# A change to a kernel

A Trainium2 kernel in raw Bass. Each change is traced through the code before it is run; then its result is given, and at the end why.

## The inputs

From the reference program:

~~~python
D_MODEL = 1024
BATCH = 1
SEQ = 256
DEPTH = 1
DEC_BATCH = 1
DEC_SEQ = 1024
PAST_LEN = 128
H_RET = 4
DK_RET = 128
DV_RET = 128
RET_CHUNK = 128
H_HG = 4
DK_HG = 128
DV_HG = 128
HG_CHUNK = 64
N_EXPERTS = 16
CAPACITY_FACTOR = 2
D_EXPERT = 2048
ROPE_BASE = 10000.0
NORM_EPS = 1e-6
RET_QK = H_RET * DK_RET
RET_V = H_RET * DV_RET
HG_K = H_HG * DK_HG
HG_V = H_HG * DV_HG
COL_SIZES = [RET_QK, RET_QK, RET_V, RET_V, HG_K, HG_V, HG_K, HG_K, HG_V, D_MODEL, D_MODEL]
D_IN = int(sum(COL_SIZES))
kernel_name = "hybrid_bidir_retention_hgrn2_ec_moe"
_drawn_inputs = setup_inputs
def setup_inputs(seed: int = 0) -> dict:
    key = jax.random.key(seed)
    ks = jax.random.split(key, 24)
    nrm = lambda k, shape, scale: jax.random.normal(k, shape, jnp.float32) * scale
    gain = lambda k, shape: 1.0 + 0.01 * jax.random.normal(k, shape, jnp.float32)
    L, D = DEPTH, D_MODEL
    return {
        "x_prompt": nrm(ks[0], (BATCH, SEQ, D), 1.0),
        "x_sample": nrm(ks[1], (DEC_BATCH, DEC_SEQ, D), 1.0),
        "c_prompt": nrm(ks[2], (BATCH, D), 1.0),
        "c_sample": nrm(ks[3], (DEC_BATCH, D), 1.0),
        "w_ada": nrm(ks[4], (L, D, 6 * D), 0.5 * D ** -0.5),
        "b_ada": nrm(ks[5], (L, 6 * D), 0.01),
        "g_pre1": gain(ks[6], (L, D)),
        "g_post1": gain(ks[7], (L, D)),
        "w_in": nrm(ks[8], (L, D, D_IN), D ** -0.5),
        "gn_ret": gain(ks[9], (L, RET_V)),
        "gn_hg": gain(ks[10], (L, HG_V)),
        "lb_logits": nrm(ks[11], (L + 1, HG_K), 0.5),
        "w_br_ret": nrm(ks[12], (L, RET_V, D), RET_V ** -0.5),
        "w_br_hg": nrm(ks[13], (L, HG_V, D), HG_V ** -0.5),
        "w_out": nrm(ks[14], (L, D, D), D ** -0.5),
        "g_pre2": gain(ks[15], (L, D)),
        "g_post2": gain(ks[16], (L, D)),
        "w_router": nrm(ks[17], (L, D, N_EXPERTS), D ** -0.5),
        "w_gate": nrm(ks[18], (L, N_EXPERTS, D, D_EXPERT), D ** -0.5),
        "w_up": nrm(ks[19], (L, N_EXPERTS, D, D_EXPERT), D ** -0.5),
        "w_down": nrm(ks[20], (L, N_EXPERTS, D_EXPERT, D), D_EXPERT ** -0.5),
    }
def setup_inputs(seed=0):
    import zlib
    import numpy as np
    out = dict(_drawn_inputs(seed))
    spreads = {}
    factors = {'g_pre1': 2.843,
     'g_post1': 3.163,
     'gn_ret': 6.272,
     'gn_hg': 5.029,
     'g_pre2': 2.682,
     'g_post2': 8.0}
    for name, (base, spread) in spreads.items():
        noise = np.random.default_rng([zlib.crc32(name.encode()), seed]).standard_normal(out[name].shape)
        drawn = base * np.exp(spread * noise) if base else spread * noise
        out[name] = __import__('jax').numpy.asarray(drawn.astype(out[name].dtype))
    for name, factor in factors.items():
        out[name] = (out[name] * factor).astype(out[name].dtype)
    return out
~~~

## The kernel

This version passes the check below. Parts that the changes do not touch are left out, as marked.

~~~python
from contextlib import ExitStack
import numpy as np
import concourse.bass as bass
from concourse import mybir
F32 = mybir.dt.float32
F32R = mybir.dt.float32r
U32 = mybir.dt.uint32
U8 = mybir.dt.uint8
ALU = mybir.AluOpType
ACT = mybir.ActivationFunctionType
AX_X = mybir.AxisListType.X
P = 128
D = 1024
KC = D // P
SEQS = (256, 1024)
NTOK = sum(SEQS)
NT = NTOK // P
TILE_GROUP = [0 if t < SEQS[0] // P else 1 for t in range(NT)]
FIRST_TILE = [TILE_GROUP.index(g) for g in range(2)]
# ... lines 20 to 25 left out
HIGH_BITS = 0xFFFFF000
LOG_FORGET_MIN = -20.0
NE = 16
DE = 2048
CAPS = tuple(2 * s // NE for s in SEQS)
# ... lines 31 to 36 stand in the diff
    inv = (f(1.0) / (f(10000.0) ** (np.arange(half, dtype=f) / f(half)))).astype(f)
    ang = np.arange(SEQS[1], dtype=f)[:, None] * inv[None, :]
    cs = np.stack([np.cos(ang), np.sin(ang)], 1).astype(f)
    rot = cs.reshape(SEQS[1] // P, P, 2, half).transpose(1, 0, 2, 3)
    pos = np.arange(P, dtype=np.float64)
# ... lines 42 to 56 left out
    leaves = np.stack([leaf & (j <= i), leaf & (j >= i)], 1).astype(f)
    return {
        "ident": np.eye(P, dtype=f),
        "flip": np.ascontiguousarray(np.eye(P, dtype=f)[::-1]),
        "rot": np.ascontiguousarray(rot),
# ... lines 62 to 67 stand in the diff
        sb = lambda n, s, d=F32: ctx.enter_context(nc.sbuf_tensor(n, s, d))
        sems = []
        def sem(n):
            sems.append(ctx.enter_context(nc.semaphore("m_" + n)))
            return sems[-1]
        W = 256
        PER = D // W
        NJ = 6 * PER
# ... lines 76 to 97 left out
        ps_x = [ctx.enter_context(nc.psum_tensor(f"ps_x{i}", [P, 512], F32)) for i in range(4)]
        s_c, s_bias, s_small, s_masks = sem("c"), sem("bias"), sem("small"), sem("masks")
# ... lines 100 to 102 left out
        s_cols, s_ss, s_var, s_rstd, s_xn = sem("cols"), sem("ss"), sem("var"), sem("rstd"), sem("xn")
        s_xt, s_xact, s_xdve = sem("xt"), sem("xact"), sem("xdve")
        s_rows, s_lb, s_gstore, s_head = sem("rows"), sem("lb"), sem("gstore"), sem("head")
# ... lines 106 to 111 left out
        def evacuate(eng, u):
            tl, hf = divmod(u, 2)
            g = TILE_GROUP[tl]
            eng.wait_ge(s_xt, u + 1)
            for c in range(4):
                cc = 4 * hf + c
                dst, src = t.hT[:, cc, tl * P:(tl + 1) * P], ps_x[u % 4][:, c * P:(c + 1) * P]
                a, b = t.scale1[:, cc, g:g + 1], t.shift1[:, cc, g:g + 1]
                if u % 2 == 0:
                    ins = eng.activation(dst, src, ACT.Identity, scale=a, bias=b)
                else:
                    ins = eng.tensor_scalar(dst, src, a, b, ALU.mult, ALU.add)
            ins.then_inc(s_xact if u % 2 == 0 else s_xdve, 1)
# ... lines 125 to 127 left out
        def _(sp):
# ... lines 129 to 132 left out
            with nc.allow_non_contiguous_dma(reason="vectors into columns, once"):
# ... lines 134 to 137 left out
                sp.dma_start(mod[:], t.b_ada.to_broadcast([2, 6 * D])).then_inc(s_bias, 16)
# ... lines 139 to 149 left out
            for j in range(NW, NJ):
                load_w(j)
                i = (j - NW) // 2
                if (j - NW) % 2 == 0 and i < NX:
                    g = TILE_GROUP[2 * i]
                    rows = (t.x_prompt, t.x_sample)[g][0].rearrange("(t p) d -> p t d", p=P)
# ... lines 156 to 172 left out
        def _(pe):
# ... lines 174 to 188 left out
            def turn(u):
                tl, hf = divmod(u, 2)
# ... lines 191 to 302 left out
def phase_heads(nc, t):
    with ExitStack() as ctx:
        sb = lambda n, s, d=F32: ctx.enter_context(nc.sbuf_tensor(n, s, d))
        psum = lambda n: ctx.enter_context(nc.psum_tensor(n, [P, 512], F32))
        names = []
        def sem(n):
            names.append(ctx.enter_context(nc.semaphore("h_" + n)))
            return names[-1]
        w, rot, masks, leaves, ones = t.w_head, t.rot, t.masks, t.leaves, t.ones
        ret_c = sb("ret_c", [P, 388])
        cols = sb("cols", [P, 4])
# ... lines 314 to 339 left out
        NS = 4
        ps_s = [psum(f"ps_s{i}") for i in range(NS)]
        ps_t = [psum(f"ps_t{i}") for i in range(2)]
# ... lines 343 to 356 left out
        s_prob, s_state, s_y, s_ycopy = sem("prob"), sem("state"), sem("y"), sem("ycopy")
        s_rec, s_sqrt, s_norm, s_out = sem("rec"), sem("sqrt"), sem("norm"), sem("out")
        s_cols = sem("cols")
        s_rq = sem("rq")
        units = [("ff", b) for b in range(3)] + [("fb", b) for b in range(3)] + [("q", b) for b in range(3)]
        NF = len(units)
# ... lines 363 to 871 left out
    pe.matmul(out, w_high, x_high, start=start, stop=False)
    pe.matmul(out, w_high, x_low, start=False, stop=False)
    return pe.matmul(out, w_low, x_high, start=False, stop=stop)
# ... lines 875 to 879 left out
        sb = lambda n, s, d=F32: ctx.enter_context(nc.sbuf_tensor(n, s, d))
        sem = lambda n: ctx.enter_context(nc.semaphore("z_" + n))
        w_z = sb("w_z", [P, 2, 2, KC, P])
        w_high, w_low = (sb(n, [P, 2, 2, KC, P], F32R) for n in ("w_high", "w_low"))
# ... lines 884 to 887 left out
        s_mm, s_sig = sem("mm"), sem("sig")
        s_store = [sem(f"store{i}") for i in range(2)]
        s_cut, s_high, s_low = sem("cut"), sem("high"), sem("low")
# ... lines 891 to 1008 left out
def phase_merge(nc, t):
    with ExitStack() as ctx:
        sb = lambda n, s, d=F32: ctx.enter_context(nc.sbuf_tensor(n, s, d))
        sem = lambda n: ctx.enter_context(nc.semaphore("g_" + n))
        yT, w_br = t.yT, t.w_br
# ... lines 1014 to 1019 left out
        s_cut, s_high, s_low = sem("cut"), sem("high"), sem("low")
        w_out_v = t.w_out[0].rearrange("(c p) n -> c p n", p=P)
        ps = [[ctx.enter_context(nc.psum_tensor(f"ps_g{i}{k}", [P, 512], F32)) for k in range(2)] for i in range(2)]
        s_mm, s_free, s_part, s_add = (sem(n) for n in ("mm", "free", "part", "add"))
# ... lines 1024 to 1107 left out
def phase_residual(nc, t):
    with ExitStack() as ctx:
        sb = lambda n, s, d=F32: ctx.enter_context(nc.sbuf_tensor(n, s, d))
        sem = lambda n: ctx.enter_context(nc.semaphore("r_" + n))
        psum = lambda n: ctx.enter_context(nc.psum_tensor(n, [P, 512], F32))
        w_r, gate = t.w_r, t.gate1
# ... lines 1114 to 1126 left out
        ps_t = [psum(f"ps_rt{i}") for i in range(2)]
# ... lines 1128 to 1133 left out
        xs = [t.x_prompt[0], t.x_sample[0]]
# ... lines 1135 to 1170 left out
        def _(pe):
            def out(tl):
                if tl >= 2:
                    pe.wait_ge(s["scaled"], tl - 1)
                pe.wait_ge(s["mhigh"], tl + 1)
                pe.wait_ge(s["mlow"], tl + 1)
                for hf in range(2):
                    sl = slice(hf * 512, (hf + 1) * 512)
                    for c in range(KC):
                        mm = split_products(pe, ps_o[tl % 2][hf][:], m_high[:, tl % 2, c], m_low[:, tl % 2, c],
                                            t.w_out_high[:, c, sl], t.w_out_low[:, c, sl], c == 0, c == KC - 1)
                mm.then_inc(s["o"], 1)
# ... lines 1183 to 1212 left out
            for g, (o, m) in enumerate(TGRP):
                bank = [ps_o[0][0], ps_o[0][1], ps_o[1][0]][g]
# ... lines 1215 to 1218 left out
        def _(act):
            def squares(tl):
                act.wait_ge(s["o"], tl + 1)
                for hf in range(2):
                    ins = act.activation(junk[:, hf * 512:(hf + 1) * 512], ps_o[tl % 2][hf][:], ACT.Square,
# ... lines 1224 to 1238 left out
            def modulate(tl):
# ... lines 1240 to 1243 left out
                for c in range(4):
                    ins = act.activation(h2T[:, tl % 2, c], ps_t[0][:, c * P:(c + 1) * P], ACT.Identity,
                                         scale=t.scale2[:, c, g:g + 1], bias=t.shift2[:, c, g:g + 1])
                ins.then_inc(s["ta"], 1)
            def high(tl):
                act.wait_ge(s["cut"], tl + 1)
                if tl >= 2:
                    act.wait_ge(s["o"], tl - 1)
                act.activation(m_high[:, tl % 2], cut[:, tl % 2], ACT.Copy).then_inc(s["mhigh"], 1)
# ... lines 1253 to 1267 left out
        def _(dve):
            def split(tl):
# ... lines 1270 to 1276 left out
                dve.tensor_tensor(m_low[:, tl % 2], raw, cut[:, tl % 2], ALU.subtract).then_inc(s["mlow"], 1)
# ... lines 1278 to 1286 left out
            def scaled(tl):
# ... lines 1288 to 1292 left out
                for hf in range(2):
                    sl = slice(hf * 512, (hf + 1) * 512)
                    ins = dve.scalar_tensor_tensor(out=x1[:, tl % 3, sl], in0=ps_o[tl % 2][hf][:],
# ... lines 1296 to 1298 left out
                dve.sem_inc(s["scaled"], 1)
            def modulate(tl):
# ... lines 1301 to 1304 left out
                for c in range(4):
                    ins = dve.tensor_scalar(h2T[:, tl % 2, 4 + c], ps_t[1][:, c * P:(c + 1) * P],
                                            t.scale2[:, 4 + c, g:g + 1], t.shift2[:, 4 + c, g:g + 1], ALU.mult, ALU.add)
                ins.then_inc(s["tv"], 1)
            def logits(tl):
                dve.wait_ge(s["l"], tl + 1)
                dve.tensor_copy(lgT[:, tl * P:(tl + 1) * P], ps_l[tl % 2][0:NE, 0:P]).then_inc(s["lc"], 1)
# ... lines 1312 to 1330 left out
            dve.tensor_tensor(lg[:], lp, mx[:].unsqueeze(2).to_broadcast([P, NT, NE]), ALU.subtract).then_inc(s["sm"], 1)
# ... lines 1332 to 1334 left out
            dve.reciprocal(mx[:], mx[:])
            dve.drain()
            dve.tensor_tensor(lg[:], lg[:], mx[:].unsqueeze(2).to_broadcast([P, NT, NE]), ALU.mult).then_inc(s["aff"], 1)
            for g, (o, m) in enumerate(BLKS):
# ... lines 1339 to 1348 stand in the diff
        sem = lambda n: ctx.enter_context(nc.semaphore("c_" + n))
        CS, CP = CAPS[1], CAPS[0]
        HALF = SEQS[1] // 2
        R = 3 * NE
        aff = sb("aff", [R, HALF])
        best = sb("best", [R, CS])
# ... lines 1355 to 1360 stand in the diff
        ps = ctx.enter_context(nc.psum_tensor("ps_c", [P, 512], F32))
        ps_b = ctx.enter_context(nc.psum_tensor("ps_cb", [P, 512], F32))
        s_a, s_flip, s_f, s_t, s_cols, s_b = (sem(n) for n in ("a", "flip", "f", "t", "cols", "b"))
        block = ctx.enter_context(nc.Block())
        @block.sync
        def _(sp):
            for h in range(2):
                o = SEQS[0] + h * HALF
# ... lines 1369 to 1378 stand in the diff
            for k in range(0, CS, 8):
                v = best[:, k:k + 8]
                dve.max(out=v, in_=aff[:])
                dve.drain()
                dve.max_index(out=found[:, k:k + 8], in_max=v, in_values=aff[:])
                dve.match_replace(out=aff[:], in_to_replace=v, in_values=aff[:], imm_value=-1.0)
                dve.drain()
            dve.tensor_copy(foundf[:], found[:])
            dve.drain()
            dve.sem_inc(s_f, 1)
# ... lines 1389 to 1398 stand in the diff
            dve.tensor_tensor(t.gate_s[:, 0:NE], a, b, ALU.max)
            dve.tensor_tensor(place[:], a_at, b_at, ALU.subtract)
            dve.drain()
            dve.tensor_scalar(place[:], place[:], float(-HALF), None, ALU.add)
            dve.drain()
            dve.tensor_tensor(place[:], place[:], first[:], ALU.mult)
# ... lines 1405 to 1632 stand in the diff
        sem = lambda n: ctx.enter_context(nc.semaphore("o_" + n))
        moe = sb("moe", [P, NT, D])
        x1, gate = t.x1_sb, t.gate2
        junk = sb("junk_o", [P, D])
        ss = sb("ss_o", [P, NT])
        s_ss, s_var, s_std, s_moe, s_y, s_st = (sem(n) for n in ("ss", "var", "std", "moe", "y", "st"))
# ... lines 1639 to 1642 left out
        def _(sp):
            for k in range(NT // 2):
                sl = slice(2 * k, 2 * k + 2)
                sp.dma_start(moe[:, sl], t.moe_dram.rearrange("(t p) d -> p t d", p=P)[:, sl]).then_inc(s_m[k], 16)
            for tl in range(NT):
                g = TILE_GROUP[tl]
                o = (tl - FIRST_TILE[g]) * P
                sp.wait_ge(s_y, tl + 1)
# ... lines 1651 to 1665 left out
        def _(dve):
# ... lines 1667 to 1673 left out
            for tl in range(NT):
# ... lines 1675 to 1677 left out
                dve.scalar_tensor_tensor(out=moe[:, tl], in0=moe[:, tl], scalar=ss[:, tl:tl + 1],
                                         in1=gate[:, TILE_GROUP[tl]], op0=ALU.mult, op1=ALU.mult).then_inc(s_moe, 1)
        @block.gpsimd
        def _(pool):
            for tl in range(NT):
                pool.wait_ge(s_moe, tl + 1)
                pool.tensor_tensor(x1[:, tl], x1[:, tl], moe[:, tl], ALU.add).then_inc(s_y, 1)
class Tensors:
    pass
def build_program(nc, ins, outs):
    t = Tensors()
    t.x_prompt, t.x_sample, t.c_prompt, t.c_sample = (ins["x_prompt"], ins["x_sample"], ins["c_prompt"], ins["c_sample"])
    t.w_ada, t.b_ada, t.g_pre1, t.g_post1 = (ins["w_ada"], ins["b_ada"], ins["g_pre1"], ins["g_post1"])
    t.w_in, t.gn_ret, t.gn_hg, t.lb_logits = (ins["w_in"], ins["gn_ret"], ins["gn_hg"], ins["lb_logits"])
# ... lines 1692 to 1698 stand in the diff
    t.yT_dram = scratch("yT_dram", (2, HEADS, P, NTOK))
    t.sig_dram = scratch("sig_dram", (KC, P, 2, NTOK))
    t.x1_dram = scratch("x1_dram", (NTOK, D))
# ... lines 1702 to 1709 stand in the diff
        t.scale1, t.shift1 = sb("scale1", [P, KC, 2]), sb("shift1", [P, KC, 2])
        t.scale2, t.shift2 = sb("scale2", [P, KC, 2]), sb("shift2", [P, KC, 2])
        t.head_cols = sb("head_cols", [P, HEADS, 4])
        with ExitStack() as mix:
            t.hT = mix.enter_context(nc.sbuf_tensor("hT", [P, KC, NTOK], F32))
# ... lines 1715 to 1724 left out
            t.w_br = mix.enter_context(nc.sbuf_tensor("w_br", [P, 2, 2, HEADS, P], F32))
            t.w_br_v = [w[0].rearrange("(h p) (o x) -> o p h x", p=P, o=KC) for w in (t.w_br_ret, t.w_br_hg)]
            t.s_branch = mix.enter_context(nc.semaphore("branch"))
            t.s_branch1 = mix.enter_context(nc.semaphore("branch1"))
            phase_branch_gates(nc, t)
            t.mergedT = mix.enter_context(nc.sbuf_tensor("mergedT", [P, KC, NTOK], F32))
            t.w_out_high, t.w_out_low = (mix.enter_context(nc.sbuf_tensor(n, [P, KC, D], F32R))
                                         for n in ("w_out_high", "w_out_low"))
            t.w_r = mix.enter_context(nc.sbuf_tensor("w_r", [P, KC, NE], F32))
            t.gate1 = mix.enter_context(nc.sbuf_tensor("gate1", [P, 2, D], F32))
# ... lines 1735 to 1746 stand in the diff
        "gn_hg", "lb_logits", "w_br_ret", "w_br_hg", "w_out", "g_pre2", "g_post2", "w_router", "w_gate", "w_up", "w_down"]
def kernel(**inputs):
    import concourse.bacc as _bacc
    from concourse.bass_utils import run_bass_kernel_spmd as _run
    nc = _bacc.Bacc("TRN2", target_bir_lowering=False, num_devices=1)
    arrays, ins, outs = {}, {}, {}
    for prefix, group in (("in_", {n: inputs[n] for n in _INS}), ("const_", shape_constants())):
        for name, a in group.items():
# ... lines 1755 to 1757 left out
            ins[key] = nc.dram_tensor(prefix + name, a.shape, mybir.dt.from_np(a.dtype), kind="ExternalInput").ap()
    for name, s in (("y_prompt", SEQS[0]), ("y_sample", SEQS[1])):
        outs[name] = nc.dram_tensor("out_" + name, (1, s, D), F32, kind="ExternalOutput").ap()
# ... lines 1761 to 1763 left out
~~~

## The check

Each version is built for the chip and then run in the instruction-level simulator with its race detector on. The run must end, and the outputs must be finite and agree with the reference within bounds. A version can fail by a data race, a semaphore race, a deadlock, NaN or inf, wrong values, a read of memory that it has not written, or a refusal by the build. The simulator fills memory that was never written with NaN and refuses most reads of bytes that still belong to an earlier tile.

## Change 1, to the kernel above

~~~diff
--- before.py
+++ after.py
@@ -31,6 +31,8 @@
 CAPT = sum(CAPS)
 BLKS = [(0, 512), (512, 512), (1024, 256)]
 TGRP = [(0, 4), (4, 4), (8, 2)]
+FB_N = DE // 512
+NBLK = NE * FB_N
 def shape_constants():
     f = np.float32
     half = 64
@@ -62,6 +64,7 @@
         "ret": ret,
         "masks": np.ascontiguousarray(np.stack(masks, 1).astype(f)),
         "leaves": np.ascontiguousarray(leaves),
+        "quarter": (np.arange(P) // 32).astype(f).reshape(P, 1),
     }
 def phase_modulation(nc, t):
     with ExitStack() as ctx:
@@ -1339,10 +1342,29 @@
                 bank = [ps_o[0][0], ps_o[0][1], ps_o[1][0]][g]
                 dve.wait_ge(s["at"], g + 1)
                 dve.tensor_copy(affT[:, o:o + m], bank[0:NE, 0:m]).then_inc(s["done"], 1)
-def expert_load(eng, t, ring, slot, e, j, sem):
-    eng.dma_start(ring[:, slot, 0:8].rearrange("p k f -> p k f"), t.w_gate_v[e][:, j]).then_inc(sem, 16)
-    eng.dma_start(ring[:, slot, 8:16], t.w_up_v[e][:, j]).then_inc(sem, 16)
-    eng.dma_start(ring[:, slot, 16:24].rearrange("p (c k) f -> p c (k f)", c=2), t.w_down_v[e][:, j]).then_inc(sem, 16)
+def weight_pieces():
+    order = []
+    for b in range(NBLK + 1):
+        if b < NBLK:
+            order += [("gu", b, i) for i in range(4)]
+        if b >= 1:
+            order += [("d", b - 1, i) for i in range(2)]
+    return order
+PIECES_W = weight_pieces()
+NPW = len(PIECES_W)
+RAW = 10
+SPLIT = 4
+def load_piece(sp, t, s):
+    kind, b, i = PIECES_W[s]
+    e, fb = divmod(b, FB_N)
+    slot = t.ring[:, s % RAW]
+    if kind == "gu":
+        halves = [v[e, fb][:, 2 * i:2 * i + 2] for v in (t.w_gate_v, t.w_up_v)]
+    else:
+        halves = [t.w_down_v[e, fb][:, 2 * i + k:2 * i + k + 1] for k in range(2)]
+    for h, src in enumerate(halves):
+        dst = slot[:, h * 1024:(h + 1) * 1024].rearrange("p (c f) -> p c f", c=src.shape[1])
+        sp.dma_start(dst, src).then_inc(t.s_ring[s % RAW], 16)
 def phase_choice(nc, t):
     with ExitStack() as ctx:
         sb = lambda n, s, d=F32: ctx.enter_context(nc.sbuf_tensor(n, s, d))
@@ -1355,6 +1377,9 @@
         found = sb("found", [R, CS], U32)
         foundf = sb("foundf", [R, CS])
         flip = sb("flip", [P, P])
+        quarter = sb("quarter", [P, 1])
+        four = sb("four", [P, 2, NE])
+        four_ident = sb("four_ident", [CP, P])
         cols = sb("cols_c", [P, 2, R])
         first = sb("first", [P, NE])
         place = sb("place", [P, NE])
@@ -1369,10 +1394,13 @@
                 sp.dma_start(aff[h * NE:(h + 1) * NE], t.aff_dram[:, o:o + HALF]).then_inc(s_a, 16)
             sp.dma_start(aff[2 * NE:R, 0:SEQS[0]], t.aff_dram[:, 0:SEQS[0]]).then_inc(s_a, 16)
             sp.dma_start(flip[:], t.c_flip).then_inc(s_flip, 16)
-            for j in range(4):
-                expert_load(sp, t, t.ring, j, 0, j, t.s_ring[j])
+            sp.dma_start(quarter[:], t.c_quarter).then_inc(s_flip, 16)
+            for j in range(RAW):
+                load_piece(sp, t, j)
         @block.vector
         def _(dve):
+            for q in range(4):
+                dve.tensor_copy(four_ident[:, q * CP:(q + 1) * CP], t.ident[0:CP, 0:CP])
             dve.memset(aff[2 * NE:R, SEQS[0]:HALF], -1.0)
             dve.drain()
             dve.wait_ge(s_a, 48)
@@ -1389,10 +1417,15 @@
             dve.wait_ge(s_t, 1)
             dve.tensor_copy(cols[:], ps[:, 0:2 * R].rearrange("p (k r) -> p k r", k=2)).then_inc(s_cols, 1)
             dve.drain()
-            dve.tensor_copy(t.gate_p[:, 0:NE], cols[0:CP, 0, 2 * NE:R])
-            dve.tensor_copy(t.idx_p[:, 0:NE], cols[0:CP, 1, 2 * NE:R])
-            dve.tensor_copy(t.idx_p[:, NE:NE + 1], cols[0:CP, 1, 2 * NE:2 * NE + 1])
+            dve.tensor_copy(t.idx_p[:], cols[0:CP, 1, 2 * NE:R])
             dve.wait_ge(s_b, 1)
+            dve.wait_ge(s_flip, 32)
+            dve.tensor_copy(four[:], ps_b[:, 2 * NE:4 * NE].rearrange("p (k n) -> p k n", k=2))
+            dve.drain()
+            dve.tensor_copy(t.gate_q[:], four[:, 0])
+            dve.tensor_scalar(four[:, 1], four[:, 1], 4.0, quarter[:], ALU.mult, ALU.add)
+            dve.drain()
+            dve.tensor_copy(t.idx_q[:], four[:, 1])
             a, b = cols[:, 0, 0:NE], ps_b[:, 0:NE]
             a_at, b_at = cols[:, 1, 0:NE], ps_b[:, NE:2 * NE]
             dve.tensor_tensor(first[:], a, b, ALU.is_ge)
@@ -1405,228 +1438,309 @@
             dve.drain()
             dve.tensor_tensor(place[:], place[:], b_at, ALU.add)
             dve.drain()
-            dve.tensor_scalar(t.idx_s[:, 0:NE], place[:], float(SEQS[0] + HALF), None, ALU.add)
-            dve.tensor_scalar(t.idx_s[:, NE:NE + 1], place[:, 0:1], float(SEQS[0] + HALF), None, ALU.add)
+            dve.tensor_scalar(t.idx_s[:], place[:], float(SEQS[0] + HALF), None, ALU.add)
         @block.tensor
         def _(pe):
             pe.wait_ge(s_f, 1)
             pe.transpose(ps[:, 0:R], best[:], t.ident[0:R, 0:R])
             pe.transpose(ps[:, R:2 * R], foundf[:], t.ident[0:R, 0:R]).then_inc(s_t, 1)
-            pe.wait_ge(s_flip, 16)
+            pe.wait_ge(s_flip, 32)
             pe.wait_ge(s_cols, 1)
             for k in range(2):
-                mm = pe.matmul(ps_b[:, k * NE:(k + 1) * NE], flip[:], cols[:, k, NE:2 * NE], start=True, stop=True)
+                pe.matmul(ps_b[:, k * NE:(k + 1) * NE], flip[:], cols[:, k, NE:2 * NE], start=True, stop=True)
+            for k in range(2):
+                mm = pe.matmul(ps_b[:, (2 + k) * NE:(3 + k) * NE], four_ident[:], cols[0:CP, k, 2 * NE:R], start=True, stop=True)
             mm.then_inc(s_b, 1)
 def phase_experts(nc, t):
     CS, CP = CAPS[1], CAPS[0]
-    NJ = DE // 256
-    NQ = 2 * NJ
     with ExitStack() as ctx:
         sb = lambda n, s, d=F32: ctx.enter_context(nc.sbuf_tensor(n, s, d))
         sem = lambda n: ctx.enter_context(nc.semaphore("e_" + n))
         psum = lambda n: ctx.enter_context(nc.psum_tensor(n, [P, 512], F32))
-        rows_s = sb("rows_s", [CS, D])
-        rows_p = sb("rows_p", [CP, D])
-        xT = sb("xT", [P, KC, CAPT])
-        silu = sb("silu", [P, 2, CAPT])
-        hid = sb("hid", [P, 2, CAPT])
-        yT = sb("yT_e", [P, KC, CAPT])
-        out_s = sb("out_s", [CS, D])
-        out_p = sb("out_p", [CP, D])
+        w_high, w_low = (sb(n, [P, SPLIT, 2048], F32R) for n in ("we_high", "we_low"))
+        rows_s, rows_p = sb("rows_s", [CS, D]), sb("rows_p", [CP, D])
+        xs = sb("xs", [P, 4, CS])
+        xs_high, xs_low = (sb(n, [P, 2, KC, CS], F32R) for n in ("xs_high", "xs_low"))
+        xp = sb("xp", [P, 2, KC, CP])
+        silu_s, silu_p = sb("silu_s", [CS, 512]), sb("silu_p", [P, P])
+        hid_s, hid_p = sb("hid_s", [CS, 512]), sb("hid_p", [P, P])
+        hT_high, hT_low = (sb(n, [P, 4, CS], F32R) for n in ("hidT_high", "hidT_low"))
+        hT_p = sb("hidT_p", [P, 4, CP])
+        out_s, out_p = sb("out_s", [CS, D]), sb("out_p", [P, 256])
         tick = sb("tick", [1, 2])
-        gate_s = sb("gate_now_s", [CS, 1])
-        gate_p = sb("gate_now_p", [CP, 1])
-        next_s, next_p = sb("next_s", [CS, 1], U32), sb("next_p", [CP, 1], U32)
-        now_s, now_p = sb("now_s", [CS, 1], U32), sb("now_p", [CP, 1], U32)
-        ps_gu = [psum(f"ps_gu{i}") for i in range(2)]
-        ps_y = [psum(f"ps_ye{i}") for i in range(3)]
-        ps_t = [psum(f"ps_te{i}") for i in range(3)]
-        out_banks = ps_t + [ps_gu[1]]
-        s_rows = sem("rows")
-        s_gu = sem("gu")
-        s_silu = sem("silu")
-        s_hid = sem("hid")
-        s_down = sem("down")
-        s_xt = sem("xt")
-        s_xact, s_xdve = sem("xact"), sem("xdve")
-        s_yact, s_ydve = sem("yact"), sem("ydve")
-        s_yt = sem("yt")
-        s_oact, s_odve = sem("oact"), sem("odve")
-        s_gate = sem("gate")
-        s_last = sem("last")
-        s_add = sem("add")
-        s_stored = sem("stored")
-        def chunks(bank):
-            return range(3 * bank, min(3 * bank + 3, KC))
+        ps_g, ps_u, ps_p = psum("ps_eg"), psum("ps_eu"), psum("ps_ep")
+        ps_y, ps_yp = [psum(f"ps_ey{i}") for i in range(2)], psum("ps_eyp")
+        ps_h, ps_x = psum("ps_eh"), psum("ps_ex")
+        s_high, s_low, s_used = sem("high"), sem("low"), sem("used")
+        s_pg, s_pd = sem("pg"), sem("pd")
+        s_silu, s_silup, s_hid, s_hidp = sem("silu"), sem("silup"), sem("hid"), sem("hidp")
+        s_ht, s_hth, s_htl, s_htp = sem("ht"), sem("hth"), sem("htl"), sem("htp")
+        s_rows, s_xt, s_xev, s_xh, s_xl = sem("rows"), sem("xt"), sem("xev"), sem("xh"), sem("xl")
+        s_oact, s_odve, s_oprompt = sem("oact"), sem("odve"), sem("oprompt")
+        s_add, s_stored, s_last = sem("add"), sem("stored"), sem("last")
+        first_d = {b: s for s, (kind, b, i) in enumerate(PIECES_W) if kind == "d" and i == 0}
+        first_gu = {b: s for s, (kind, b, i) in enumerate(PIECES_W) if kind == "gu" and i == 0}
+        def x_round(b):
+            return b // FB_N + 1, b % FB_N - 1
+        def has_x(b):
+            return b < NBLK and b % FB_N >= 1 and b // FB_N + 1 < NE
         block = ctx.enter_context(nc.Block())
         @block.sync
         def _(sp):
-            with sp.Fori(0, NE - 1) as e:
-                for j in range(NJ):
-                    sp.wait_ge(s_down, e * NQ + 2 * (j + 1))
-                    expert_load(sp, t, t.ring, j % 4, e if j < 4 else e + 1, (j + 4) % NJ, t.s_ring[j % 4])
             sp.dma_start(t.gate2[:], t.gates_dram[1].unsqueeze(0).to_broadcast([P, 2, D])).then_inc(s_last, 16)
-            sp.dma_start(t.x1_sb[:], t.x1_dram.rearrange("(t p) d -> p t d", p=P)).then_inc(s_last, 16)
-            for j in range(4):
-                sp.wait_ge(s_down, (NE - 1) * NQ + 2 * (j + 1))
-                expert_load(sp, t, t.ring, j, NE - 1, j + 4, t.s_ring[j])
+            for s in range(RAW, NPW):
+                kind, b, i = PIECES_W[s - RAW]
+                sp.wait_ge(s_low, s - RAW + 1)
+                sp.wait_ge(s_pg if kind == "gu" else s_pd, b + 1)
+                load_piece(sp, t, s)
+            sp.wait_ge(s_pg, NBLK)
+            sp.dma_start(t.x1_sb, t.x1_dram.rearrange("(t p) d -> p t d", p=P)).then_inc(s_last, 16)
             sp.wait_ge(s_last, 32)
         @block.gpsimd
         def _(pool):
             def take_waits():
                 pool.tensor_tensor(tick[:, 1:2], tick[:, 0:1], tick[:, 0:1], ALU.add)
                 pool.drain()
-            def gather():
+            def gather(e):
+                if e >= 1:
+                    pool.wait_ge(s_xt, 3 * e)
+                    take_waits()
+                for rows, idx in ((rows_s, t.idx_s), (rows_p, t.idx_p)):
+                    pool.indirect_dma_start(out=rows[:], out_offset=None, in_=t.xn_dram,
+                                            in_offset=bass.IndirectOffsetOnAxis(ap=idx[:, e:e + 1], axis=0)).then_inc(s_rows, 16)
+            pool.memset(tick[:], 0.0)
+            pool.drain()
+            gather(0)
+            for e in range(NE):
+                if e + 1 < NE:
+                    gather(e + 1)
+                pool.wait_ge(s_oact, e + 1)
+                pool.wait_ge(s_oprompt, e + 1)
+                pool.wait_ge(s_odve, e + 1)
                 take_waits()
-                fetch()
-            def fetch():
-                pool.indirect_dma_start(out=rows_s[:], out_offset=None, in_=t.xn_dram,
-                                        in_offset=bass.IndirectOffsetOnAxis(ap=next_s[:, 0:1], axis=0)).then_inc(s_rows, 16)
-                pool.indirect_dma_start(out=rows_p[:], out_offset=None, in_=t.xn_dram,
-                                        in_offset=bass.IndirectOffsetOnAxis(ap=next_p[:, 0:1], axis=0)).then_inc(s_rows, 16)
-            pool.memset(tick[:], 0.0)
-            pool.sem_inc(s_stored, 1)
-            pool.tensor_copy(next_s[:], t.idx_s[:, 0:1])
-            pool.tensor_copy(next_p[:], t.idx_p[:, 0:1])
-            pool.drain()
-            fetch()
-            with pool.Fori(0, NE) as e:
-                pool.wait_ge(s_rows, e * 32 + 32)
-                pool.tensor_copy(next_s[:], t.idx_s[:, bass.ds(e + 1, 1)])
-                pool.tensor_copy(next_p[:], t.idx_p[:, bass.ds(e + 1, 1)])
-                pool.wait_ge(s_xt, e * 3 + 3)
-                gather()
-                pool.tensor_copy(now_s[:], t.idx_s[:, bass.ds(e, 1)])
-                pool.tensor_copy(now_p[:], t.idx_p[:, bass.ds(e, 1)])
-                pool.drain()
-                pool.wait_ge(s_oact, e * 2 + 3)
-                pool.wait_ge(s_odve, e * 2 + 3)
-                take_waits()
-                pool.indirect_dma_start(out=t.moe_dram, out_offset=bass.IndirectOffsetOnAxis(ap=now_s[:, 0:1], axis=0),
+                pool.indirect_dma_start(out=t.moe_dram, out_offset=bass.IndirectOffsetOnAxis(ap=t.idx_s[:, e:e + 1], axis=0),
                                         in_=out_s[:], in_offset=None, compute_op=ALU.add).then_inc(s_add, 16)
-                pool.indirect_dma_start(out=t.moe_dram, out_offset=bass.IndirectOffsetOnAxis(ap=now_p[:, 0:1], axis=0),
+                pool.indirect_dma_start(out=t.moe_dram.rearrange("n (q d) -> (n q) d", q=4),
+                                        out_offset=bass.IndirectOffsetOnAxis(ap=t.idx_q[:, e:e + 1], axis=0),
                                         in_=out_p[:], in_offset=None, compute_op=ALU.add).then_inc(s_add, 16)
-                pool.wait_ge(s_add, e * 32 + 32)
+                pool.wait_ge(s_add, 32 * (e + 1))
                 take_waits()
                 pool.sem_inc(s_stored, 1)
         @block.tensor
         def _(pe):
-            def turn_rows(bank):
-                for k, c in enumerate(chunks(bank)):
-                    o = k * CAPT
-                    pe.transpose(ps_t[bank][:, o:o + CS], rows_s[:, c * P:(c + 1) * P], t.ident[:])
-                    mm = pe.transpose(ps_t[bank][:, o + CS:o + CAPT], rows_p[:, c * P:(c + 1) * P], t.ident[0:CP, 0:CP])
+            def turn_x(e, r):
+                n = 3 * e + r
+                if r == 0:
+                    pe.wait_ge(s_rows, 32 * (e + 1))
+                if n >= 1:
+                    pe.wait_ge(s_xev, n)
+                for k in range(4 if r < 2 else KC):
+                    if r < 2:
+                        c = 4 * r + k
+                        mm = pe.transpose(ps_x[:, k * P:(k + 1) * P], rows_s[:, c * P:(c + 1) * P], t.ident[:])
+                    else:
+                        mm = pe.transpose(ps_x[:, k * CP:(k + 1) * CP], rows_p[:, k * P:(k + 1) * P], t.ident[0:CP, 0:CP])
                 mm.then_inc(s_xt, 1)
-            def gate_up(q, e):
-                j, f = divmod(q, 2)
-                w = t.ring[:, j % 4]
-                if f == 0:
-                    pe.wait_ge(t.s_ring[j % 4], e * 96 + 48 * (j // 4 + 1))
-                pe.wait_ge(s_hid, e * NQ + (q + 1))
-                if q == 1:
-                    pe.wait_ge(s_odve, e * 2 + 1)
-                for m in range(2):
-                    for c in range(KC):
-                        mm = pe.matmul(ps_gu[q % 2][:, m * CAPT:(m + 1) * CAPT], w[:, 8 * m + c, f * P:(f + 1) * P],
-                                       xT[:, c], start=(c == 0), stop=(c == KC - 1))
-                mm.then_inc(s_gu, 1)
-            def down(q, e):
-                j, f = divmod(q, 2)
-                w = t.ring[:, j % 4, 16 + 4 * f:20 + 4 * f].rearrange("p k f -> p (k f)")
-                pe.wait_ge(s_hid, e * NQ + (q + 3))
+            def gate_up(b, i):
+                e = b // FB_N
+                s = first_gu[b] + i
+                if i == 0:
+                    pe.wait_ge(s_xl, 2 * (e + 1))
+                    if b >= 1:
+                        pe.wait_ge(s_hid, b)
+                pe.wait_ge(s_low, s + 1)
+                for k in range(2):
+                    c = 2 * i + k
+                    wg_h, wg_l, wu_h, wu_l = (w[:, s % SPLIT, m * 1024 + k * 512:m * 1024 + (k + 1) * 512]
+                                              for m in range(2) for w in (w_high, w_low))
+                    xh, xl = xs_high[:, e % 2, c], xs_low[:, e % 2, c]
+                    pe.matmul(ps_g[:], xh, wg_h, start=(c == 0), stop=False)
+                    pe.matmul(ps_g[:], xh, wg_l, start=False, stop=False)
+                    pe.matmul(ps_u[:], xh, wu_h, start=(c == 0), stop=False)
+                    pe.matmul(ps_u[:], xh, wu_l, start=False, stop=False)
+                    pe.matmul(ps_g[:], xl, wg_h, start=False, stop=(c == KC - 1))
+                    mm = pe.matmul(ps_u[:], xl, wu_h, start=False, stop=(c == KC - 1))
+                mm.then_inc(s_used, 1)
+            def turn_hidden(b):
+                pe.wait_ge(s_hid, b + 1)
+                pe.wait_ge(s_hidp, b + 1)
+                for k in range(4):
+                    pe.transpose(ps_h[:, k * P:(k + 1) * P], hid_s[:, k * P:(k + 1) * P], t.ident[:])
+                pe.transpose(ps_p[:, 256:256 + P], hid_p[:], t.ident[:]).then_inc(s_ht, 1)
+            def gate_up_prompt(b):
+                e = b // FB_N
+                if b % FB_N == 0:
+                    pe.wait_ge(s_xev, 3 * (e + 1))
+                if b >= 1:
+                    pe.wait_ge(s_htp, b)
                 for c in range(KC):
-                    o = c % 3 * CAPT
-                    mm = pe.matmul(ps_y[c // 3][:, o:o + CAPT], w[:, c * P:(c + 1) * P], hid[:, q % 2],
-                                   start=(q == 0 and c % 3 == 0), stop=(q == NQ - 1), skip_group_check=True)
-                mm.then_inc(s_down, 1)
-            pe.wait_ge(s_rows, 32)
-            for bank in range(3):
-                turn_rows(bank)
-            with pe.Fori(0, NE) as e:
-                pe.wait_ge(s_xact, e * 2 + 2)
-                pe.wait_ge(s_xdve, e + 1)
-                for q in range(NQ):
-                    gate_up(q, e)
-                    if q >= 1:
-                        down(q - 1, e)
-                pe.wait_ge(s_rows, e * 32 + 64)
-                pe.wait_ge(s_oact, e * 2 + 1)
-                pe.wait_ge(s_odve, e * 2 + 1)
-                turn_rows(0)
-                turn_rows(1)
-                down(NQ - 1, e)
-                turn_rows(2)
-                pe.wait_ge(s_yact, e + 1)
+                    s = first_gu[b] + c // 2
+                    w = t.ring[:, s % RAW].rearrange("p (m c f) -> p m c f", m=2, c=2)
+                    for j in range(4):
+                        mm = pe.matmul(ps_p[32 * j:32 * j + 32, 0:256], xp[:, e % 2, c], w[:, :, c % 2, j * P:(j + 1) * P],
+                                       start=(c == 0), stop=(c == KC - 1), tile_position=(0, 32 * j))
+                mm.then_inc(s_pg, 1)
+            def down_prompt(b):
+                pe.wait_ge(s_htp, b + 1)
+                pe.wait_ge(s_low, first_d[b] + 2)
+                if b % FB_N == 0 and b >= FB_N:
+                    pe.wait_ge(s_oprompt, b // FB_N)
                 for k in range(4):
-                    bank = out_banks[k]
-                    if k < 2:
-                        pe.wait_ge(s_ydve, e * 2 + (k + 1))
-                    if k in (0, 2):
-                        pe.wait_ge(s_xact, e * 2 + (3 + k // 2))
-                    elif k == 1:
-                        pe.wait_ge(s_xdve, e + 2)
-                    n, o = (CS, 0) if k < 2 else (CP, CS)
-                    for c in range(4):
-                        mm = pe.transpose(bank[0:n, c * P:(c + 1) * P], yT[:, 4 * (k % 2) + c, o:o + n], t.ident[:])
-                    mm.then_inc(s_yt, 1)
-        def rows_to_xT(eng, bank, act):
-            for k, c in enumerate(chunks(bank)):
-                for g, (o, n) in ((1, (0, CS)), (0, (CS, CP))):
-                    dst, src = xT[:, c, o:o + n], ps_t[bank][:, k * CAPT + o:k * CAPT + o + n]
-                    a, b = t.scale2[:, c, g:g + 1], t.shift2[:, c, g:g + 1]
-                    ins = eng.activation(dst, src, ACT.Identity, scale=a, bias=b) if act else \
-                        eng.tensor_scalar(dst, src, a, b, ALU.mult, ALU.add)
-            return ins
+                    w = t.ring[:, (first_d[b] + k // 2) % RAW, (k % 2) * 1024:(k % 2 + 1) * 1024]
+                    for j in range(4):
+                        mm = pe.matmul(ps_yp[32 * j:32 * j + 32, 0:256], hT_p[:, k], w[:, j * 256:(j + 1) * 256],
+                                       start=(b % FB_N == 0 and k == 0), stop=(b % FB_N == FB_N - 1 and k == 3),
+                                       tile_position=(0, 32 * j))
+                mm.then_inc(s_pd, 1)
+            def down(b, i):
+                s = first_d[b] + i
+                begin, end = b % FB_N == 0, b % FB_N == FB_N - 1
+                if i == 0:
+                    pe.wait_ge(s_htl, b + 1)
+                    if begin and b >= FB_N:
+                        pe.wait_ge(s_oact, b // FB_N)
+                        pe.wait_ge(s_odve, b // FB_N)
+                pe.wait_ge(s_low, s + 1)
+                for kl in range(2):
+                    k = 2 * i + kl
+                    for hf in range(2):
+                        sl = slice(kl * 1024 + hf * 512, kl * 1024 + (hf + 1) * 512)
+                        h, l = w_high[:, s % SPLIT, sl], w_low[:, s % SPLIT, sl]
+                        pe.matmul(ps_y[hf][:], hT_high[:, k], h, start=(begin and k == 0), stop=False)
+                        pe.matmul(ps_y[hf][:], hT_high[:, k], l, start=False, stop=False)
+                        mm = pe.matmul(ps_y[hf][:], hT_low[:, k], h, start=False, stop=(end and k == 3))
+                mm.then_inc(s_used, 1)
+            for r in range(3):
+                turn_x(0, r)
+            for b in range(NBLK + 1):
+                if b < NBLK:
+                    gate_up(b, 0)
+                    gate_up(b, 1)
+                if b >= 1:
+                    turn_hidden(b - 1)
+                if has_x(b):
+                    turn_x(*x_round(b))
+                if b < NBLK:
+                    gate_up(b, 2)
+                    gate_up(b, 3)
+                    gate_up_prompt(b)
+                if b >= 1:
+                    down_prompt(b - 1)
+                    down(b - 1, 0)
+                    down(b - 1, 1)
         @block.scalar
         def _(act):
-            act.sem_inc(s_oact, 1)
-            act.wait_ge(s_xt, 1)
-            rows_to_xT(act, 0, True).then_inc(s_xact, 1)
-            act.wait_ge(s_xt, 3)
-            rows_to_xT(act, 2, True).then_inc(s_xact, 1)
-            with act.Fori(0, NE) as e:
-                for q in range(NQ):
-                    act.wait_ge(s_gu, e * NQ + (q + 1))
-                    act.activation(silu[:, q % 2], ps_gu[q % 2][:, 0:CAPT], ACT.Silu).then_inc(s_silu, 1)
-                act.wait_ge(s_xt, e * 3 + 4)
-                rows_to_xT(act, 0, True).then_inc(s_xact, 1)
-                act.wait_ge(s_down, e * NQ + NQ)
-                act.activation(yT[:, 3:6], ps_y[1][:, 0:3 * CAPT].rearrange("p (c n) -> p c n", c=3),
-                               ACT.Copy).then_inc(s_yact, 1)
-                act.wait_ge(s_xt, e * 3 + 6)
-                rows_to_xT(act, 2, True).then_inc(s_xact, 1)
-                act.wait_ge(s_gate, e + 1)
-                act.wait_ge(s_stored, e + 1)
-                act.wait_ge(s_yt, e * 4 + 1)
-                act.activation(out_s[:, 0:512], ps_t[0][:], ACT.Identity, scale=gate_s[:, 0:1]).then_inc(s_oact, 1)
-                act.wait_ge(s_yt, e * 4 + 3)
-                act.activation(out_p[:, 0:512], ps_t[2][0:CP, :], ACT.Identity, scale=gate_p[:, 0:1]).then_inc(s_oact, 1)
+            def high(s):
+                act.wait_ge(t.s_ring[s % RAW], 32 * (s // RAW + 1))
+                if s >= SPLIT:
+                    act.wait_ge(s_used, s - SPLIT + 1)
+                act.activation(w_high[:, s % SPLIT], t.ring[:, s % RAW], ACT.Copy).then_inc(s_high, 1)
+            def hidden_high(b):
+                act.wait_ge(s_ht, b + 1)
+                act.activation(hT_high[:], ps_h[:].rearrange("p (k n) -> p k n", k=4), ACT.Copy).then_inc(s_hth, 1)
+            def x_high(e, r):
+                if r < 2:
+                    act.wait_ge(s_xev, 3 * e + r + 1)
+                    act.activation(xs_high[:, e % 2, 4 * r:4 * r + 4], xs[:], ACT.Copy).then_inc(s_xh, 1)
+            def out(e):
+                act.wait_ge(s_used, first_d[FB_N * e + FB_N - 1] + 2)
+                if e >= 1:
+                    act.wait_ge(s_stored, e)
+                act.activation(out_s[:, 0:512], ps_y[0][:], ACT.Identity, scale=t.gate_s[:, e:e + 1]).then_inc(s_oact, 1)
+            high(0)
+            high(1)
+            for r in range(2):
+                x_high(0, r)
+            high(2)
+            high(3)
+            for b in range(NBLK + 1):
+                if b >= 1:
+                    high(first_d[b - 1])
+                    high(first_d[b - 1] + 1)
+                    hidden_high(b - 1)
+                if has_x(b):
+                    x_high(*x_round(b))
+                if b + 1 < NBLK:
+                    high(first_gu[b + 1])
+                if b < NBLK:
+                    act.wait_ge(s_used, first_gu[b] + 4)
+                    act.activation(silu_s[:], ps_g[:], ACT.Silu).then_inc(s_silu, 1)
+                if b + 1 < NBLK:
+                    high(first_gu[b + 1] + 1)
+                if b < NBLK:
+                    act.wait_ge(s_pg, b + 1)
+                    act.activation(silu_p[:], ps_p[:, 0:P], ACT.Silu).then_inc(s_silup, 1)
+                if b + 1 < NBLK:
+                    high(first_gu[b + 1] + 2)
+                if b >= 1 and b % FB_N == 0:
+                    out(b // FB_N - 1)
+                if b + 1 < NBLK:
+                    high(first_gu[b + 1] + 3)
         @block.vector
         def _(dve):
-            dve.sem_inc(s_hid, 2)
-            dve.sem_inc(s_odve, 1)
-            dve.wait_ge(s_xt, 2)
-            rows_to_xT(dve, 1, False).then_inc(s_xdve, 1)
-            with dve.Fori(0, NE) as e:
-                for q in range(NQ):
-                    dve.wait_ge(s_silu, e * NQ + (q + 1))
-                    dve.tensor_tensor(hid[:, q % 2], silu[:, q % 2], ps_gu[q % 2][:, CAPT:2 * CAPT],
-                                      ALU.mult).then_inc(s_hid, 1)
-                dve.wait_ge(s_oact, e * 2 + 1)
-                dve.tensor_copy(gate_s[:], t.gate_s[:, bass.ds(e, 1)])
-                dve.tensor_copy(gate_p[:], t.gate_p[:, bass.ds(e, 1)])
+            def low(s):
+                dve.wait_ge(s_high, s + 1)
+                dve.tensor_tensor(w_low[:, s % SPLIT], t.ring[:, s % RAW], w_high[:, s % SPLIT], ALU.subtract).then_inc(s_low, 1)
+            def hidden_low(b):
+                dve.wait_ge(s_ht, b + 1)
+                dve.tensor_copy(hT_p[:], ps_p[:, 256:256 + P].rearrange("p (k n) -> p k n", k=4)).then_inc(s_htp, 1)
+                dve.wait_ge(s_hth, b + 1)
+                dve.tensor_tensor(hT_low[:], ps_h[:].rearrange("p (k n) -> p k n", k=4), hT_high[:], ALU.subtract).then_inc(s_htl, 1)
+            def x_rows(e, r):
+                n = 3 * e + r
+                dve.wait_ge(s_xt, n + 1)
+                g, m, c0 = (1, 4, 4 * r) if r < 2 else (0, KC, 0)
+                w = CS if r < 2 else CP
+                a, b = (v[:, c0:c0 + m, g:g + 1].to_broadcast([P, m, w]) for v in (t.scale2, t.shift2))
+                dst = xs[:] if r < 2 else xp[:, e % 2]
+                if r < 2 and 2 * e + r >= 1:
+                    dve.wait_ge(s_xl, 2 * e + r)
+                dve.tensor_tensor(dst, ps_x[:, 0:m * w].rearrange("p (c n) -> p c n", c=m), a, ALU.mult)
                 dve.drain()
-                dve.sem_inc(s_gate, 1)
-                dve.wait_ge(s_xt, e * 3 + 5)
-                rows_to_xT(dve, 1, False).then_inc(s_xdve, 1)
-                dve.wait_ge(s_down, e * NQ + NQ)
-                dve.tensor_copy(yT[:, 0:3], ps_y[0][:, 0:3 * CAPT].rearrange("p (c n) -> p c n", c=3)).then_inc(s_ydve, 1)
-                dve.tensor_copy(yT[:, 6:8], ps_y[2][:, 0:2 * CAPT].rearrange("p (c n) -> p c n", c=2)).then_inc(s_ydve, 1)
-                dve.wait_ge(s_stored, e + 1)
-                dve.wait_ge(s_yt, e * 4 + 2)
-                dve.tensor_scalar(out_s[:, 512:D], ps_t[1][:], gate_s[:, 0:1], None, ALU.mult).then_inc(s_odve, 1)
-                dve.wait_ge(s_yt, e * 4 + 4)
-                dve.tensor_scalar(out_p[:, 512:D], ps_gu[1][0:CP, :], gate_p[:, 0:1], None, ALU.mult).then_inc(s_odve, 1)
+                dve.tensor_tensor(dst, dst, b, ALU.add).then_inc(s_xev, 1)
+            def x_low(e, r):
+                if r < 2:
+                    dve.wait_ge(s_xh, 2 * e + r + 1)
+                    dve.tensor_tensor(xs_low[:, e % 2, 4 * r:4 * r + 4], xs[:], xs_high[:, e % 2, 4 * r:4 * r + 4],
+                                      ALU.subtract).then_inc(s_xl, 1)
+            def out(e):
+                dve.wait_ge(s_pd, FB_N * (e + 1))
+                if e >= 1:
+                    dve.wait_ge(s_stored, e)
+                dve.tensor_scalar(out_p[:], ps_yp[:, 0:256], t.gate_q[:, e:e + 1], None, ALU.mult).then_inc(s_oprompt, 1)
+                dve.wait_ge(s_used, first_d[FB_N * e + FB_N - 1] + 2)
+                dve.tensor_scalar(out_s[:, 512:D], ps_y[1][:], t.gate_s[:, e:e + 1], None, ALU.mult).then_inc(s_odve, 1)
+            low(0)
+            low(1)
+            for r in range(3):
+                x_rows(0, r)
+                x_low(0, r)
+            low(2)
+            low(3)
+            for b in range(NBLK + 1):
+                if b >= 1:
+                    low(first_d[b - 1])
+                    low(first_d[b - 1] + 1)
+                    hidden_low(b - 1)
+                if has_x(b):
+                    x_rows(*x_round(b))
+                    x_low(*x_round(b))
+                if b + 1 < NBLK:
+                    low(first_gu[b + 1])
+                if b < NBLK:
+                    dve.wait_ge(s_silu, b + 1)
+                    dve.tensor_tensor(hid_s[:], silu_s[:], ps_u[:], ALU.mult).then_inc(s_hid, 1)
+                if b + 1 < NBLK:
+                    low(first_gu[b + 1] + 1)
+                if b < NBLK:
+                    dve.wait_ge(s_silup, b + 1)
+                    dve.tensor_tensor(hid_p[:], silu_p[:], ps_p[:, P:2 * P], ALU.mult).then_inc(s_hidp, 1)
+                if b + 1 < NBLK:
+                    low(first_gu[b + 1] + 2)
+                if b >= 1 and b % FB_N == 0:
+                    out(b // FB_N - 1)
+                if b + 1 < NBLK:
+                    low(first_gu[b + 1] + 3)
 def phase_output(nc, t):
     with ExitStack() as ctx:
         sb = lambda n, s, d=F32: ctx.enter_context(nc.sbuf_tensor(n, s, d))
@@ -1692,7 +1806,7 @@
     t.w_br_ret, t.w_br_hg, t.w_out, t.g_pre2 = (ins["w_br_ret"], ins["w_br_hg"], ins["w_out"], ins["g_pre2"])
     t.g_post2, t.w_router, t.w_gate, t.w_up = (ins["g_post2"], ins["w_router"], ins["w_gate"], ins["w_up"])
     t.w_down, t.c_ident, t.c_rot, t.c_ret = (ins["w_down"], ins["c_ident"], ins["c_rot"], ins["c_ret"])
-    t.c_masks, t.c_leaves, t.c_flip = ins["c_masks"], ins["c_leaves"], ins["c_flip"]
+    t.c_masks, t.c_leaves, t.c_flip, t.c_quarter = ins["c_masks"], ins["c_leaves"], ins["c_flip"], ins["c_quarter"]
     t.y_prompt, t.y_sample = outs["y_prompt"], outs["y_sample"]
     scratch = lambda n, s: nc.dram_tensor(n, s, F32).ap()
     t.gates_dram = scratch("gates_dram", (2, 2, D))
@@ -1702,8 +1816,8 @@
     t.xn_dram = scratch("xn_dram", (NTOK, D))
     t.moe_dram = scratch("moe_dram", (NTOK, D))
     t.aff_dram = scratch("aff_dram", (NE, NTOK))
-    t.w_gate_v, t.w_up_v = (w[0].rearrange("e (k p) (j f) -> e p j k f", p=P, f=256) for w in (t.w_gate, t.w_up))
-    t.w_down_v = t.w_down[0].rearrange("e (j c p) d -> e p j c d", p=P, c=2)
+    t.w_gate_v, t.w_up_v = (w[0].rearrange("e (c p) (b f) -> e b p c f", p=P, f=512) for w in (t.w_gate, t.w_up))
+    t.w_down_v = t.w_down[0].rearrange("e (b k p) d -> e b p k d", p=P, k=4)
     with ExitStack() as ctx:
         sb = lambda n, s, d=F32: ctx.enter_context(nc.sbuf_tensor(n, s, d))
         t.ident = sb("ident", [P, P])
@@ -1735,12 +1849,13 @@
             t.s_next = mix.enter_context(nc.semaphore("next"))
             phase_merge(nc, t)
             phase_residual(nc, t)
-        t.ring = sb("ring", [P, 4, 24, 256])
-        t.s_ring = [ctx.enter_context(nc.semaphore(f"ring{i}")) for i in range(4)]
-        t.gate_s, t.gate_p = sb("gate_s", [CAPS[1], NE]), sb("gate_p", [CAPS[0], NE])
-        t.idx_s, t.idx_p = sb("idx_s", [CAPS[1], NE + 1], U32), sb("idx_p", [CAPS[0], NE + 1], U32)
+        t.ring = sb("ring", [P, RAW, 2048])
+        t.s_ring = [ctx.enter_context(nc.semaphore(f"ring{i}")) for i in range(RAW)]
+        t.gate_s, t.gate_q = sb("gate_s", [CAPS[1], NE]), sb("gate_q", [P, NE])
+        t.idx_s, t.idx_p, t.idx_q = sb("idx_s", [CAPS[1], NE], U32), sb("idx_p", [CAPS[0], NE], U32), sb("idx_q", [P, NE], U32)
         phase_choice(nc, t)
-        t.x1_sb, t.gate2 = sb("x1_sb", [P, NT, D]), sb("gate2", [P, 2, D])
+        t.gate2 = sb("gate2", [P, 2, D])
+        t.x1_sb = t.ring[:, 4:9].rearrange("p s (a d) -> p (s a) d", d=D)
         phase_experts(nc, t)
         phase_output(nc, t)
 _INS = ["x_prompt", "x_sample", "c_prompt", "c_sample", "w_ada", "b_ada", "g_pre1", "g_post1", "w_in", "gn_ret",
~~~

### Trace

1. The diff, in order.
- Constants: `FB_N = 4`, `NBLK = 64`; new constant `quarter` of [128, 1].
- `expert_load` gives way to `weight_pieces`, `RAW = 10`, `SPLIT = 4` and `load_piece`, with 32 per piece on `s_ring[s % 10]`.
- `phase_choice`: new `quarter`, `four`, `four_ident`; two more matmuls into `ps_b[:, 32:64]`; new `gate_q` and `idx_q`; `s_flip` waits go from 16 to 32.
- `phase_experts`: rewritten without loops, with eight PSUM tensors and 24 semaphores.
- Build: new weight views, `ring` [128, 10, 2048], and `x1_sb` as a view of ring slots 4 to 8.

2. Space. CAPS = (32, 128). Bytes per partition:
- ring 81920; split weights 65536; rows 8192; xs 2048; `xs_high`/`xs_low` 16384; xp 2048
- silu and hid 5120; hT 4096 + 512; outputs 5120; gate2 8192; tick and small tables about 1500

The sum is about 200700 against about 212800 usable, so more than 5 KiB remains. PSUM holds g, u, p, y0, y1, yp, h, x: exactly 8 banks.

3. Piece order. gu0 is 0..3; for b >= 1, gu b starts at 6b-2 and d(b-1) at 6b+2. d63 is 382, 383, so NPW = 384. PE raises `s_used` for `gate_up(b,0..3)` and then `down(b-1,0..1)`, the same order. ACT and DVE also walk 0..3, 4..7, then 8, 9, 10..., so `s_used >= s-3` names piece s-4. Each `s_ring` wait is `32 * (s // 10 + 1)`, the full total of both DMAs. Slot reuse waits `s_low` (DVE, and through `s_high` ACT) and `s_pg` or `s_pd` (PE). Every reader is covered.

4. Does the prefetch close a cycle? At b=0 ACT runs high(4), which needs used 1; silu needs 4; high(7) needs 4. At b=1 high(8) and high(9) need used 5 and 6, from `gate_up(1,0)` and `gate_up(1,1)`, which need `s_hid` 1 and `s_low` 5, 6, all from round 0. Then `turn_hidden(0)` raises `s_ht`; high(10) needs 7; silu needs 8; high(12) and high(13) need `down(0,0)` and `down(0,1)`, whose `s_low` 9, 10 and `s_htl` 1 come earlier on DVE. Ring: gu(b+1) refills slots of gu(b-1) and d(b-2), both consumed in PE round b-1. At b=4, out(0) needs used 28 = `down(3,1)`, whose inputs are ready. At b=64, out(15) needs used 384, exactly the total. No cycle.

5. Token gathers. `gather(e)` waits `s_xt >= 3e`. `gather(2)` follows the first add on Pool; that add needs out(0) in round 4, and PE asks for `s_rows` 96 only in round 5. x for expert e is made in rounds 4e-3..4e-1. `xp` and `xs_high` halves e%2 were last read by expert e-2 in rounds up to 4e-5, before the `s_xt` that the writers follow directly or through `s_xev`. `xs` reuse waits `s_xl >= 2e+r`: 1 for (0,1), 2 for (1,0). Ordered.

6. Is bank `ps_p` touched by two engines at once? `turn_hidden(b)` writes columns 256..383 after `s_hidp >= b+1`, which follows both the ACT and the DVE read. `gate_up_prompt(b)` waits `s_htp >= b`, so the DVE copy has left the bank. `silu_p` waits `s_pg`, the DVE product waits `s_silup`. For `ps_h`, DVE's subtraction waits `s_hth`, and the next transposes come after PE waited `s_htl`. `ps_g`/`ps_u`: `s_hid >= b` stands before each new group. `ps_y`: `s_oact` and `s_odve`; `ps_yp`: `s_oprompt`. These close it.

7. Written bits. `ps_p[32*j:32*j+32]` and `ps_yp` start four groups in one bank, one per quadrant. The Trainium skill's PSUM page states that a first matmul clears the bank only on the quadrants it writes, so quadrant j leaves the others alone. `tile_position=(0, 32*j)` matches the output start. The moving operand is [128, 2, 128] against a 256-column output: equal counts. How strictly the builder compares these shapes is not printed.

8. Prompt layout. Partition 32j+i holds token i, hidden j*128..; the transpose puts hidden chunk j at columns 32j.., so `hT_p[:, k]` is chunk k. `down_prompt` puts output columns j*256.. on quadrant j. `four_ident` repeats index and gate per quadrant, and `idx_q = 4*idx + quarter` addresses the `(n q) d` view with rows of 256. Consistent. Two adds in flight hit disjoint rows (sample against prompt), and each expert ends on `s_add >= 32(e+1)`.

9. Choice phase. `four_ident` is written at the head of DVE, with drains before the op that raises `s_cols`, on which PE waits. `quarter` lands under `s_flip >= 32`, both DMAs. `four` is drained before use; `gate_q` reads part 0 while the scalar op writes part 1. The K=32 matmuls share rows with the K=128 ones, so they are not disjoint row tiles.

10. Split precision. Weights go by `ACT.Copy` straight to F32R without the earlier `cut`. If the write rounds, `w_low` carries the remainder; if it does not, `w_low` is zero and one reduced-precision product is left, after the routing is already fixed. Either way the error should be small, yet the bound is not printed. The generator yields `wg_h, wg_l, wu_h, wu_l` in the unpacked order.

11. WAR on small buffers. `silu_s(b)` waits used gu(b,3), after PE took `s_hid >= b`. `hid_s(b)` follows `turn_hidden(b-1)` through the same increment. `hT_high(b)` waits `s_ht >= b+1`, issued after `down(b-1)`; the TensorE page of the Trainium skill states that matmuls complete in program order. `out_s` waits `s_stored >= e`.

12. Does the x1 load overwrite live weights? Slots 4..8 last hold 374, 375 (d61) and 376, 377, 378 (gu63). The load waits `s_pg >= 64`. `gate_up_prompt(63)` comes after `down_prompt(61)` and all gu63 uses, and PE had waited `s_low` for 376..379. The remaining pieces 380..383 sit in slots 0..3, 379 in 9. Five slots of 2048 equal 10 * 1024. `s_last` 32 covers both DMAs, and `x1[:, tl]` indexes the view as before.

13. Forecast. No certain fault appears. The riskiest new access is the x1 load into live ring slots, closed by `sp.wait_ge(s_pg, NBLK)` with slot arithmetic. What remains is builder strictness over the column-tiled matmuls and the F32R precision. A pass is expected.

Verdict before the run: it passes the check (chance of passing: 80 in 100).

### Result

The version passed the check. It also gave the right result on a Trainium2 chip.

## Why change 1 passed

A near version failed with a data race:

~~~text
RaceCondition: Single-core race (core 0)
READ(tick) without proper synchronization with prior op WRITE(tick) which is Pool instruction #142, but this READ is only synchronized with Pool instructions through #141.
Prior Instruction I-6927 :  PL Memset out=[dt.float32@tick_set:[[2, 1], [1, 2]]] mode=Const constant=0 
Current Instruction I-6935 :  PL TensorTensor wait:S[e_xt]>=3 out=[dt.float32@tick_set+1:[[2, 1], [1, 1]]] in=[dt.float32@tick_set:[[2, 1], [1, 1]], dt.float32@tick_set:[[2, 1], [1, 1]]] op=AluOpType.add 
~~~

From that version to this one (the hunks that bear on the fault; 10 others are left out):

~~~diff
--- before.py
+++ after.py
@@ -1510,4 +1510,5 @@
                                             in_offset=bass.IndirectOffsetOnAxis(ap=idx[:, e:e + 1], axis=0)).then_inc(s_rows, 16)
             pool.memset(tick[:], 0.0)
+            pool.drain()
             gather(0)
             for e in range(NE):
~~~

The version holds at the point where its near copy broke: Pool's scratch tile `tick`. `pool.memset(tick[:], 0.0)` writes both columns. `gather(0)` skips its `if e >= 1` branch, so it issues only indirect DMAs. `gather(1)` then does `pool.wait_ge(s_xt, 3 * e)`, which is 3, and `take_waits()`, whose `tensor_tensor` reads `tick[:, 0:1]`.

The near version had no `pool.drain()` between that memset and that read. Its message names exactly this pair: the prior Memset I-6927 is Pool instruction #142, and the TensorTensor I-6935, with `wait:S[e_xt]>=3`, is synchronized only through #141. The wait on `s_xt` reports PE's transposes and says nothing about Pool's own memset. The passing version adds `pool.drain()` directly before `gather(0)`.

The deciding rule comes from the message: program order on Pool does not count as completion of an earlier write. The GPSIMD page agrees in part, since completion does not hold back the next Pool instruction, but its stale-read case concerns different cores. Here both operands are on one partition, and the sum written to `tick` feeds no output, so harm on a chip from the missing drain is unlikely; not run.

The wider rewrite holds through its slot, PSUM and ring waits.

The trace in hindsight. The forecast was right. Steps 3, 4, 6 and 12 carried it: recounting gives NPW = 384, used 28 for `out(0)`, `s_htp` guarding the `ps_p` bank, and slots 4 to 8 last holding pieces 374 to 378.

The gap is Pool's own ordering. Step 5 follows `gather` and `s_xt` but does not test the memset of `tick` against `take_waits()`, the one place where the near version failed; the `pool.drain()` that closes it is not named.

Step 7 left open the builder's view of the column-tiled shapes, and step 10 left open the F32R precision. The pass settles both for this check, and the chip run gave the right result. Step 10 was an estimate, not a bound.

To carry over. When a Pool program is rewritten with a scratch tile whose compute ops carry waits, check each first read of that tile for a covering wait or an explicit drain after the memset that fills it; a wait on another engine's semaphore that says nothing about Pool's own write does not cover it in the checker.
